# A change to a kernel

A Trainium2 kernel in raw Bass. Each change is traced through the code before it is run; then its result is given, and at the end why.

## The inputs

From the reference program:

~~~python
D_MODEL = 1024
BATCH = 1
SEQ = 256
DEPTH = 2
HEAD_DIM = 64
A_HEADS = 8
A_KV_HEADS = 2
B_GROUPS = ((128, 1), (512, 4), (2048, 16))
B_HEADS_PER_GROUP = 4
B_HEADS = len(B_GROUPS) * B_HEADS_PER_GROUP
GRID_W = 64
ROPE_THETA = 10000.0
Q_BLOCK = 128
N_EXPERTS = 16
N_GROUPS = 4
EXPERTS_PER_GROUP = N_EXPERTS // N_GROUPS
TOP_K = 2
D_EXPERT = 256
LN_EPS = 1e-5
RMS_EPS = 1e-6
DN_ALPHA = (2.0 * DEPTH) ** 0.25
DN_BETA = (8.0 * DEPTH) ** -0.25
A_Q = A_HEADS * HEAD_DIM
A_KV = A_KV_HEADS * HEAD_DIM
B_W = B_HEADS * HEAD_DIM
B_OUT = B_HEADS_PER_GROUP * HEAD_DIM
N_IN = A_Q + 2 * A_KV + 3 * B_W + 2 * D_MODEL
IN_SPLITS = (A_Q, A_Q + A_KV, A_Q + 2 * A_KV, A_Q + 2 * A_KV + B_W,
             A_Q + 2 * A_KV + 2 * B_W, A_Q + 2 * A_KV + 3 * B_W)
CHUNK = 64
N_A_LAYERS = max(1, DEPTH // 2)
N_B_LAYERS = DEPTH - N_A_LAYERS
GLA_HEADS = 4
GLA_DK = D_MODEL // 2 // GLA_HEADS
GLA_DV = D_MODEL // GLA_HEADS
GLA_GATE_RANK = 16
GLA_GATE_TAU = 16.0
DIFF_HEADS = 8
def setup_inputs(seed=0):
    out = dict(first_inputs(seed))
    for name, value in second_inputs(seed + 1).items():
        if name != "x":
            out[name + "_2"] = value
    return out
def setup_inputs(seed=0):
    import zlib
    import numpy as np
    out = dict(_drawn_inputs(seed))
    spreads = {}
    factors = {'b_ada': 3.032,
     'q_norm_g': 8.0,
     'k_norm_g': 8.0,
     'a_b_gate_2': 4.058,
     'a_g_norm_2': 7.878,
     'b_lam_k1_2': 2.88,
     'b_lam_q2_2': 64.0,
     'b_lam_k2_2': 200.0,
     'b_g_sub_2': 22.014,
     'moe_b_group_2': 7.162,
     'moe_b_router_2': 8.0}
    for name, (base, spread) in spreads.items():
        noise = np.random.default_rng([zlib.crc32(name.encode()), seed]).standard_normal(out[name].shape)
        drawn = base * np.exp(spread * noise) if base else spread * noise
        out[name] = jnp.asarray(drawn.astype(out[name].dtype))
    for name, factor in factors.items():
        out[name] = (out[name] * factor).astype(out[name].dtype)
    return out
~~~

## The kernel

This version passes the check below. Parts that the changes do not touch are left out, as marked.

~~~python
import math
from contextlib import ExitStack
import numpy as np
import concourse.bass as bass
from concourse import mybir
F32 = mybir.dt.float32
F32R = mybir.dt.float32r
BF16 = mybir.dt.bfloat16
I32 = mybir.dt.int32
ALU = mybir.AluOpType
ACT = mybir.ActivationFunctionType
AX = mybir.AxisListType.X
# ... lines 13 to 16 left out
KD = D // P
# ... lines 18 to 23 left out
NE = 16
# ... lines 25 to 47 left out
MOE_SLOTS_2 = NE * 3
# ... lines 49 to 62 left out
SLOTS = {}
N_SLOTS = 0
for _name, _n in (
# ... lines 66 to 69 left out
    + [("gla_in", 6), ("gla_out", 2), ("moe2", MOE_SLOTS_2), ("v", 1), ("kvq", 1), ("kvq_rest", 3), ("v_rest", 1), ("diff_out", 2), ("moe3", MOE_SLOTS_2)]
):
    SLOTS[_name] = N_SLOTS
# ... lines 73 to 102 left out
def in_slot(l, b):
    return SLOTS[f"in{l}"] + b + sum(x < b for x in ADA_BEHIND_IN[l])
# ... lines 105 to 113 left out
MOE_NAMES = ("moe0", "moe1", "moe2", "moe3")
def pair_slots(fc):
    return fc + fc // 2
# ... lines 117 to 133 left out
OPEN = {RING: ((SLOTS["moe0"] + 2, SLOTS["in1"]), (SLOTS["moe1"] + 2, N_SLOTS)),
        RING + 1: ((SLOTS["moe0"] + 2, SLOTS["in1"]), (SLOTS["moe1"] + 2, SLOTS["gla_in"]),
                   (SLOTS["moe2"] + 7, SLOTS["v"]), (SLOTS["moe3"] + 7, N_SLOTS)),
        RING + 2: ((SLOTS["gla_in"] + 3, N_SLOTS),),
        RING + 3: ((0, SLOTS["ada0_0"]),),
        RING + 4: ((SLOTS["gla_out"], N_SLOTS),)}
BANKS = RING + len(OPEN)
# ... lines 141 to 154 left out
RING_BANK, RING_ROUND = ring_order()
def first_of_span(s):
    b = RING_BANK[s]
    for first, end in OPEN.get(b, ()):
        if first <= s < end:
            return b not in RING_BANK[first:s]
    return False
def last_in_bank(s):
    return max(q for q in range(s) if RING_BANK[q] == RING_BANK[s])
def nth_round(s):
    return RING_ROUND[s]
def build(nc, x, consts, vecs, cols, rows, ln_vecs, stream, rel_rows, out):
    with ExitStack() as ctx:
# ... lines 168 to 287 left out
        work = [ctx.enter_context(nc.psum_tensor(f"work{i}", [P, W], F32)) for i in range(4)]
# ... lines 289 to 291 left out
        slot_loaded = [sem(f"slot_loaded{i}") for i in range(BANKS)]
# ... lines 293 to 312 left out
        logit_ready, comb_ready = sem("logit_ready"), sem("comb_ready")
# ... lines 314 to 317 left out
        counted, counts_read = sem("counted"), sem("counts_read")
# ... lines 319 to 321 left out
        sel_ready, gathered, xg_by_act, xg_by_dve = (
            sem(n) for n in ("sel_ready", "gathered", "xg_by_act", "xg_by_dve"))
# ... lines 324 to 345 left out
        def slot(s):
            return ring[RING_BANK[s]]
        FREED_BY_JOB = {}
        def slot_free(s):
            if s in FREED_BY_JOB:
                return FREED_BY_JOB[s]
            b = RING_BANK[s]
            return slot_used[b], sum(RING_BANK[q] == b and q not in FREED_BY_JOB for q in range(s + 1))
        @block.gpsimd
        def _(pool):
# ... lines 356 to 363 left out
            pool.wait_ge(slot_loaded[RING_BANK[3]], 16 * nth_round(3))
# ... lines 365 to 370 left out
            pool.wait_ge(slot_loaded[RING_BANK[5]], 16 * nth_round(5))
            pool.dma_start(vec_early, bass.AP(vecs.tensor, 0, [[0, P], [1, N_EARLY_VECS]])).then_inc(tables_loaded, 16)
            pool.dma_start(vec[:, :], bass.AP(vecs.tensor, N_EARLY_VECS, [[0, P], [1, N_VECS - N_EARLY_VECS]]))\
                .then_inc(tables_loaded, 16)
            pool.dma_start(cst[:, N_EARLY:CONST["spare"][0]], consts[:, N_EARLY:CONST["spare"][0]]).then_inc(tables_loaded, 16)
            load_ln(0)
            n_chain, n_done = [0], [0]
            def ada(l, i):
                s = SLOTS[f"ada{i}_{l}"]
                n = ada_before(l) + ada_index(l, i)
                pool.wait_ge(slot_loaded[RING_BANK[s]], 16 * nth_round(s))
                a = ada_acc[:, (n % 2) * W:(n % 2 + 1) * W]
                w = slot(s)[:, :]
                by_k = w.rearrange("p (k n) -> p k n", k=KD)
                pool.tensor_tensor(by_k, by_k, silu_c[:, :, None].to_broadcast([P, KD, W]), ALU.mult).then_inc(pool_chain, 1)
                for half in (SLOT // 2, SLOT // 4):
                    pool.wait_ge(pool_chain, n_chain[0] + 1)
                    n_chain[0] += 1
                    pool.tensor_tensor(w[:, 0:half], w[:, 0:half], w[:, half:2 * half], ALU.add).then_inc(pool_chain, 1)
                n_chain[0] += 1
                pool.wait_ge(pool_chain, n_chain[0])
                pool.wait_ge(ada_used, n - 1)
                layer, piece = ADA_IN_MIXER[l][ada_index(l, i)]
                late = piece in ADA_LATE
                done, count = (pool_chain, n_chain) if late else (ada_by_pool, n_done)
                pool.tensor_tensor(a, w[:, 0:W], w[:, W:2 * W], ALU.add).then_inc(done, 1)
                count[0] += 1
                pool.wait_ge(done, count[0])
                if late:
                    i = ADA_LATE.index(piece)
                    row_at = slice(96 * i, 96 * i + 1)
                    pool.wait_ge(rows_loaded, 16 * 7)
                    pool.tensor_tensor(a[row_at, :], a[row_at, :], early[row_at, layer * W:(layer + 1) * W], ALU.add)\
                        .then_inc(pool_chain, 1)
                    n_chain[0] += 1
                    pool.wait_ge(pool_chain, n_chain[0])
                    pool.tensor_copy(LATE_HI[:, i, :], a).then_inc(pool_chain, 1)
                    n_chain[0] += 1
                    pool.wait_ge(pool_chain, n_chain[0])
                    pool.tensor_tensor(ada_lo[:, (n % 2) * W:(n % 2 + 1) * W], a, LATE_HI[:, i, :], ALU.subtract).then_inc(ada_by_pool, 1)
                    n_done[0] += 1
                    pool.wait_ge(ada_by_pool, n_done[0])
                pool.memset(scrap[:, n:n + 1], 0.0).then_inc(slot_used[RING_BANK[s]], 1)
            def low_part(number):
                pool.wait_ge(x_hi_ready, TT * number + 1)
                pool.tensor_tensor(X_LO[:, 0, :], XN[:, 0, :], X_HI[:, 0, :], ALU.subtract).then_inc(x_lo_ready, 1)
            pool.wait_ge(act_chain, 1)
            for l in range(DEPTH):
                for i in range(ADA_BY_DVE[l], len(ADA_IN_MIXER[l]) - len(ADA_BEHIND_IN[l])):
                    ada(l, i)
                low_part(l)
# ... lines 422 to 432 stand in the diff
            C = Counts()
            J = Jobs()
            acc_groups = [0]
            pe.wait_ge(first_loaded, 16 * N_FIRST)
            pe.wait_ge(consts_set, 2)
            transposed_jobs = []
            def part_transposed(k):
                if transposed_jobs and k % 2 == 0:
                    pe.wait_ge(*transposed_jobs.pop(0))
            def natural(dst, src, w, c0, n, t, last=None, ks=range(KD)):
                for k in ks:
                    part_transposed(k)
                    ins = pe.matmul(dst, src[:, k, t * P:(t + 1) * P], w[:, k, c0:c0 + n],
                                    start=k == 0, stop=k == KD - 1)
                if last is not None:
                    ins.then_inc(last, 1)
            def natural_by_parity(dst, w, c0, n, r, last=None):
                tokens = HT.rearrange("p k (i r) -> p k r i", r=2)
                for k in range(KD):
                    ins = pe.matmul(dst, tokens[:, k, r, :], w[:, k, c0:c0 + n], start=k == 0, stop=k == KD - 1)
                if last is not None:
                    ins.then_inc(last, 1)
            def flipped(dst, src, w, c0, last=None, ks=KD, k0=0, n=P):
                for k in range(ks):
                    part_transposed(k)
                    ins = pe.matmul(dst, w[:, k, c0:c0 + n], src[:, k0 + k, :], start=k == 0, stop=k == ks - 1)
                if last is not None:
                    ins.then_inc(last, 1)
                return ins
            def begin():
                j = J.take()
                if j >= 4:
                    pe.wait_ge(bank_drained[j % 4], nth(j - 4))
                return j, work[j % 4], bank_filled[j % 4]
            def weights(s):
                pe.wait_ge(slot_loaded[RING_BANK[s]], 16 * nth_round(s))
                return slot(s)[:, :].rearrange("p (k n) -> p k n", k=KD)
            def flip_tokens(t, banks=None):
                for half in range(2):
                    pe.wait_ge(xn_ready, C.seen(xn_ready))
                    bank = banks[half] if banks else acc[t + 2 * half]
                    for k in range(4):
                        c = (4 * half + k) * P
                        ins = pe.transpose(bank[:, k * P:(k + 1) * P], XN[:, t, c:c + P], ident)
                    ins.then_inc(xt_flipped, 1)
            def flip_rows(t, half, ready):
                sums, count = ready
                pe.wait_ge(sums, count + 2 * t + half + 1)
# ... lines 481 to 504 left out
            def project_out(name, src, ready, columns, sum_rows=False):
                for t in range(TT):
                    for n in range(2):
                        w = weights(SLOTS[name] + n)
                        if t:
# ... lines 510 to 519 left out
                            release_by_sum(SLOTS[name] + n, 2 * t + n + 1)
# ... lines 521 to 529 left out
                    if k % 4 == 0:
                        pe.wait_ge(raw_taken, C.seen(raw_taken))
                    g = 32 * (k % 4)
                    ins = pe.matmul(work[0][g:g + 32, t * P:(t + 1) * P], ROUTE_W[:, k, :], HT[:, k, t * P:(t + 1) * P],
                                    start=k < 4, stop=k >= 4)
                ins.then_inc(parts_summed, 1)
            def fold_part(n, t):
                pe.wait_ge(parts_by_act, C.seen(parts_by_act))
                pe.matmul(work[1 + t][:, 0:n], PARTS[:, t * P:(t + 1) * P], const("fold")[:, 0:n],
                          start=True, stop=True).then_inc(logits_summed, 1)
            def route_logits(n, ready, between=None):
                flip_rows(1, 1, ready)
                route_part(1)
                fold_part(n, 1)
                if between is not None:
                    between()
            def wait_acc_free():
                if acc_groups[0]:
                    pe.wait_ge(acc_drained, 4 * acc_groups[0])
            def moe(number, fc):
                rest = REST[number]
                s0, per_pair = SLOTS[MOE_NAMES[number]], pair_slots(fc)
                ks = KD // fc
                before_pairs, before_jobs = PAIRS * number, 8 * number
                pe.wait_ge(chosen_ready, C.seen(chosen_ready))
                pe.wait_ge(tables_loaded, 16 * 3)
                pe.wait_ge(consts_set, 3)
                bank = work[2]
                pe.matmul(bank[:, 0:2 * NE], before_h[:, :], chosen_h[:, :], start=True, stop=False)
                pe.matmul(bank[:, NE:2 * NE], ones_h[:, :], CHOSEN[:, 0, :], start=False, stop=True).then_inc(counted, 1)
                pe.matmul(work[1][:, 0:NE], ones_h[:, :], CHOSEN[:, 0, :], start=True, stop=False)
                pe.matmul(work[1][:, 0:NE], ones_h[:, :], CHOSEN[:, 1, :], start=False, stop=True).then_inc(counted, 1)
                if number < DEPTH:
                    pe.wait_ge(late_drained, len(ADA_LATE) * (number + 1))
                def gather(double, kk, bank):
                    pe.wait_ge(sel_ready, 4 * number + double + 1)
                    parts = [(x_part, t) for x_part in (X_HI, X_LO) for t in range(TT)]
                    steps = [(k, n) for k in range(2) for n in range(4)]
                    first = double == 0 and kk == 0
                    if first:
                        steps = [(k, n) for k in range(2) for n in range(3)] + [(k, 3) for k in range(2)]
                    for i, (k, n) in enumerate(steps):
                        if first and i == 6:
                            pe.wait_ge(x_lo_ready, TT * (number + 1))
                        x_part, t = parts[n]
                        c = (2 * kk + k) * P
                        ins = pe.matmul(bank[:, k * 4 * CAP:(k + 1) * 4 * CAP], x_part[:, t, c:c + P],
                                        SEL[:, t, double * 4 * CAP:(double + 1) * 4 * CAP], start=n == 0 and not (first and k), stop=n == 3 and (k == 1 or not first))
# ... lines 578 to 587 stand in the diff
                    pe.wait_ge(xg_by_dve, n)
                def up(p):
                    banks = [work[0], work[3 if p % 2 else 1]]
                    tokens = XG[p // 2 % 2]
                    if 0 < p < PAIRS - 1:
                        wait_gathered(p)
                    if p % 2:
                        pe.wait_ge(back_ready, 4 * number + p // 2 + 1)
                    if p == 2:
                        pe.wait_ge(comb_slot_ready, 2 * number + 2)
                    for q in range(fc):
                        if p == 0 and q == fc - 1:
                            pe.wait_ge(comb_ready, number + 1)
                            pe.wait_ge(xg_by_act, 8 * number + 2)
                            sum_combs(0, 2, work[2])
                        s = s0 + p * per_pair + q
                        pe.wait_ge(slot_loaded[RING_BANK[s]], 16 * nth_round(s))
# ... lines 605 to 614 stand in the diff
                                    ins = pe.matmul(banks[half][e * CAP:(e + 1) * CAP, :], tokens[:, k, at:at + CAP],
                                                    w[:, kk, e, half * W:(half + 1) * W], start=k == 0, stop=k == KD - 1)
                        ins.then_inc(slot_used[RING_BANK[s]], 1)
                def spread_places(b):
                    for i in range(2):
                        for t in range(TT):
                            at = (2 * b + i) * 2 * CAP
                            ins = pe.transpose(work[3][:, i * T + t * P:i * T + (t + 1) * P],
                                               SEL_F[:, t, at:at + 2 * CAP], ident)
                    ins.then_inc(place_spread, 1)
                def sum_combs(first, last, bank):
                    for p in range(first, last):
                        for t in range(TT):
                            ins = pe.matmul(bank[:, p * 2 * NE:(p + 1) * 2 * NE], SEL[:, t, p * 2 * CAP:(p + 1) * 2 * CAP],
                                            COMB_PARTS[:, t, :], start=t == 0, stop=t == TT - 1)
                    ins.then_inc(comb_summed, 1)
                def flip_act(p):
                    pe.wait_ge(act_ready, before_pairs + p + 1)
                    for f in range(fc):
                        ins = pe.transpose(work[0][:, f * P:(f + 1) * P], ACTS[:, f * P:(f + 1) * P], ident)
                    ins.then_inc(act_flipped, 1)
                def scatter(p, ns=range(2)):
                    for n in ns:
                        pe.wait_ge(y_lo_ready, 2 * (before_pairs + p) + n + 1)
                        for t in range(TT):
                            for part in (Y_HI, Y_LO):
                                ins = pe.matmul(acc[2 * n + t][:, :], BACK[:, p, t * P:(t + 1) * P], part[:, n, :],
                                                start=p == 0 and part is Y_HI, stop=p == PAIRS - 1 and part is Y_LO)
                            if p == PAIRS - 1:
                                ins.then_inc(acc_filled, 1)
                def down(p):
                    banks = [work[3], work[2]] if p % 2 else [work[1], work[2]]
                    if p < PAIRS - 2:
                        wait_gathered(p + 1)
                    if p % 2 == 0:
                        spread_places(p // 2)
                    pe.wait_ge(act_t_ready, before_pairs + p + 1)
                    if p == 1:
                        sum_combs(2, PAIRS, work[1])
                    def part(w, n, f, i):
                        for e in range(2):
                            ins = pe.matmul(banks[n][e * CAP:(e + 1) * CAP, :], ACTT[:, f * P + e * CAP:f * P + (e + 1) * CAP],
                                            w[:, i, e, n * W:(n + 1) * W], start=f == 0, stop=f == fc - 1)
                        return ins
                    for d in range(fc // 2):
                        s = s0 + p * per_pair + fc + d
                        pe.wait_ge(slot_loaded[RING_BANK[s]], 16 * nth_round(s))
                        w = slot(s)[:, :].rearrange("p (f e n) -> p f e n", f=2, e=2)
                        if d < fc // 2 - 1:
# ... lines 664 to 672 left out
                        ins.then_inc(slot_used[RING_BANK[s]], 1)
                def all_tokens():
                    steps = 2 * fc
# ... lines 676 to 696 left out
                    with pe.Fori(0, PAIRS * steps) as i:
                        pe.wait_ge(rest["loaded"], i * (16 * (2 * fc + 1)) + 16 * (2 * fc + 1))
# ... lines 699 to 709 left out
                for p in range(PAIRS):
# ... lines 711 to 713 left out
                    if p < PAIRS - 2:
# ... lines 715 to 720 left out
                        for h in range(2):
                            gather(p // 2 + 1, p % 2 * 2 + h, banks[h])
# ... lines 723 to 788 left out
            s = SLOTS["ada_first"]
# ... lines 790 to 801 left out
            for l in range(DEPTH):
# ... lines 803 to 848 left out
                def gate(i):
                    s = SLOTS[f"gate{i // 2}_{l}"]
# ... lines 851 to 927 left out
                for kk in range(3):
                    j, bank, filled = begin()
                    for k in range(2):
                        for t in range(TT):
                            c = (2 * kk + k) * P
# ... lines 933 to 982 left out
                sa, sbb = SLOTS[f"pa{l}"], SLOTS[f"pb{l}"]
                pe.wait_ge(slot_loaded[RING_BANK[sa]], 16 * nth_round(sa))
                pe.wait_ge(slot_loaded[RING_BANK[sbb]], 16 * nth_round(sbb))
                wa = slot(sa)[:, :].rearrange("p (k n) -> p k n", k=4)
                wb = slot(sbb)[:, 0:2 * D].rearrange("p (k n) -> p k n", k=2)
                for c in range(KD):
                    j, bank, filled = begin()
                    ins = flipped(bank[:, 0:T], OUTT, wa, c * P, ks=4)
                    if c == KD - 1:
                        ins.then_inc(slot_used[RING_BANK[sa]], 1)
# ... lines 993 to 1003 left out
            s = SLOTS["gla_in"]
# ... lines 1005 to 1073 left out
            def flip_gla(t, kk):
                for k in range(2):
                    c = (2 * kk + k) * P
                    ins = pe.transpose(acc[kk][:, k * T + t * P:k * T + (t + 1) * P], XN[:, t, c:c + P], ident)
# ... lines 1078 to 1098 left out
            for kk in range(KD // 2):
                flip_gla(0, kk)
            gate_half(5, 1, 1, job)
            for kk in range(KD // 2):
                if kk % 2 == 0:
                    pe.wait_ge(gla_ready, 2 + kk // 2)
                flip_gla(1, kk).then_inc(gla_flipped, 1)
            transposed_jobs.extend((gla_mt_ready, kk + 1) for kk in range(KD // 2))
# ... lines 1107 to 1113 left out
            def head_pair_half(p, half):
                s = SLOTS["kvq_rest"] + p - 1 if p else SLOTS["kvq"]
                weights(s)
                two_flipped(s, half * T, last_use=half == 1)
            def values_half(b, t):
                s = SLOTS["v_rest" if b else "v"]
# ... lines 1120 to 1151 left out
            def flip_half(i):
                jobs = [begin() for _ in range(2)]
                for t in range(TT):
                    pe.wait_ge(half_ready, 2 * i + t + 1)
                    for kk, (j, bank, filled) in enumerate(jobs):
                        for k in range(2):
                            c = (4 * i + 2 * kk + k) * P
# ... lines 1159 to 1162 left out
            def out_half(n, t, half, ks=None):
                w = weights(SLOTS["diff_out"] + n)
# ... lines 1165 to 1228 left out
            for t in range(TT):
                for n in range(2):
                    if t:
# ... lines 1232 to 1241 left out
                        release_by_sum(SLOTS["diff_out"] + n, 2 * t + n + 1)
# ... lines 1243 to 1248 left out
        def _(sp):
# ... lines 1250 to 1252 left out
            sp.dma_start(slot(0)[:, :], stream[0, :, :]).then_inc(slot_loaded[RING_BANK[0]], 16)
            sp.dma_start(X, x.rearrange("(t p) d -> p t d", p=P)).then_inc(inputs_loaded, 16)
            sp.dma_start(slot(1)[:, :], stream[1, :, :]).then_inc(slot_loaded[RING_BANK[1]], 16)
            sp.dma_start(slot(2)[:, :], stream[2, :, :]).then_inc(slot_loaded[RING_BANK[2]], 16)
            def load_rel_bias():
                sp.wait_ge(rel_stored, 16)
                sp.wait_ge(*slot_free(max(s for s in range(SLOTS["v"]) if RING_BANK[s] == RING + 1)))
# ... lines 1260 to 1264 left out
            for s in range(N_FIRST, N_SLOTS):
                b = RING_BANK[s]
# ... lines 1267 to 1270 left out
                elif first_of_span(s):
                    sp.wait_ge(acc_filled, 4 * (2 * sum(s >= SLOTS[name] for name in MOE_NAMES) - 1))
                if nth_round(s) > 1:
                    sp.wait_ge(*slot_free(last_in_bank(s)))
                sp.dma_start(ring[b][:, :], stream[s, :, :]).then_inc(slot_loaded[b], 16)
                if s == SLOTS["kvq"]:
# ... lines 1277 to 1282 left out
        def _(act):
# ... lines 1284 to 1365 left out
            def moe(number, fc, func, scale, shift):
                rest = REST[number]
                s0, per_pair = SLOTS[MOE_NAMES[number]], pair_slots(fc)
# ... lines 1369 to 1376 left out
                def take_gathered(double, kk, bank, job):
                    act.wait_ge(gathered, 16 * number + job + 1)
                    for k in range(2):
                        kd = 2 * kk + k
                        ins = act.activation(XG[double % 2][:, kd, :], bank[:, k * 4 * CAP:(k + 1) * 4 * CAP], ACT.Identity,
                                             bias=shift[:, kd:kd + 1], scale=scale[:, kd:kd + 1])
                    ins.then_inc(xg_by_act, 1)
                def pair(p):
                    s = s0 + p * per_pair + fc - 1
                    act.wait_ge(*slot_free(s))
                    act.activation(SILU[:, 0:fc * P], work[0][:, 0:fc * P], ACT.Silu).then_inc(silu_ready, 1)
                    if p < PAIRS - 2:
                        bank = work[3] if p == 0 else work[1] if p % 2 else work[2]
                        take_gathered(p // 2 + 1, p % 2 * 2, bank, 4 + 2 * p)
                    act.wait_ge(act_flipped, before_pairs + p + 1)
                    act.activation(ACTT[:, 0:fc * P], work[0][:, 0:fc * P], ACT.Copy).then_inc(act_t_ready, 1)
                    banks = [work[3], work[2]] if p % 2 else [work[1], work[2]]
                    if number < DEPTH:
                        act.wait_ge(y_scaled, 2 * (before_pairs + p) + 1)
                    else:
                        act.wait_ge(half_summed, before_pairs + p + 1)
                    act.activation(Y_HI[:, 0, :], banks[0][:, :], ACT.Copy).then_inc(y_hi_ready, 1)
                    if number < DEPTH:
                        act.wait_ge(y_scaled, 2 * (before_pairs + p) + 2)
                    else:
                        act.wait_ge(*slot_free(s0 + (p + 1) * per_pair - 1))
                    act.activation(Y_HI[:, 1, :], banks[1][:, :], ACT.Copy).then_inc(y_hi_ready, 1)
                def all_tokens():
                    steps, ks = 2 * fc, KD // fc
                    for t in range(TT):
                        act.wait_ge(rest["steps_done"], t + 1)
                        for kd in range(KD):
                            ins = act.activation(HT[:, kd, t * P:(t + 1) * P], work[2 + kd // 4][:, kd % 4 * P:(kd % 4 + 1) * P],
                                                 ACT.Identity, bias=shift[:, kd:kd + 1], scale=scale[:, kd:kd + 1])
                        ins.then_inc(rest["comb_spread"], 1)
                    for b in range(PAIRS):
                        act.wait_ge(rest["steps_done"], TT + b + 1)
                        act.activation(COMB[:, 2 * b:2 * b + 2, :], work[b % 2][:, :].rearrange("p (a b) -> p a b", a=2),
                                       ACT.Copy).then_inc(rest["comb_spread"], 1)
                    with act.Fori(0, PAIRS) as i:
                        for step in range(steps):
                            e, f = step // fc, step % fc
                            act.wait_ge(rest["steps_done"], i * steps + (TT + PAIRS + step))
                            for q in range(fc):
                                w = stream[bass.ds(i * per_pair + (s0 + q), 1), :, :].rearrange("a p (k n) -> p (a k) n", k=ks)
                                for half, dst in enumerate((ALL_GATE, ALL_UP)):
                                    o = (2 * e + half) * fc * P + f * P
                                    act.dma_start(dst[:, q * ks:(q + 1) * ks, :], w[:, :, o:o + P]).then_inc(rest["loaded"], 16)
                            w = stream[bass.ds(i * per_pair + (s0 + fc + f // 2), 1), :, :].rearrange("a p n -> p (a n)")
                            o = f % 2 * 2 * D + e * D
                            act.dma_start(ALL_DOWN, w[:, o:o + D]).then_inc(rest["loaded"], 16)
                            act.wait_ge(rest["summed"], i * steps + (step + 1))
                            act.activation(ALL_SILU, work[0][:, 0:T], ACT.Silu).then_inc(rest["silu"], 1)
                if func is None:
# ... lines 1431 to 1437 stand in the diff
                take_gathered(0, 2, work[2], 2)
                if func is None:
                    table_for(ACT.Silu)
                for p in range(PAIRS):
                    if p == 4:
                        act.wait_ge(overflow_ready, C.seen(overflow_ready))
                        over = act.value_load(overflow[0:1, 0:1], min_val=0, max_val=1)
                    pair(p)
                with act.If(over == 1):
                    all_tokens()
                table_for(ACT.Sqrt)
            def ada_out(l, n, bank, drained, count):
                part, half = n // 2, n % 2
                if part % 3 == 2:
                    act.activation(GAIN[:, part // 3, half * W:half * W + T], bank[:, 0:T], ACT.Copy).then_inc(ada_used, 1)
                    act.activation(GAIN[:, part // 3, half * W + T:(half + 1) * W], bank[:, T:W],
                                   ACT.Copy).then_inc(drained, 1)
                    return
                last_ada[0] = (drained, count)
                o = (2 * (part // 3) + part % 3) * KD + 4 * half
                b, _ = COLS[f"b_ada{l}"]
                for c in range(4):
                    ins = act.activation(mod_col[:, o + c:o + c + 1], bank[:, c:c + 1], ACT.Identity,
                                         bias=col_at(b + 4 * n + c, 1))
                    if c == 0:
                        ins.then_inc(ada_used, 1)
                ins.then_inc(drained, 1)
                if part % 3:
                    act.wait_ge(drained, count)
                    act.activation(mod_col[:, o:o + 4], mod_col[:, o:o + 4], ACT.Identity, bias=const("one")).then_inc(act_chain, 1)
                    C.made(act_chain)
            def ada_after_in(l, b):
                for (layer, n), at in zip(ADA_IN_MIXER[l], ADA_SUMMED_AFTER_IN[l]):
                    if at != b:
                        continue
                    j = J.take()
                    act.wait_ge(bank_filled[j % 4], nth(j))
                    ada_out(layer, n, work[j % 4], bank_drained[j % 4], nth(j))
            fills = [0]
            def fill():
                i = fills[0]
                fills[0] += 1
                act.wait_ge(fill_filled[i % 3], i // 3 + 1)
                return acc[i % 3], fill_drained[i % 3], i // 3 + 1
            def ada_take(s, n):
                bank, drained, _ = fill()
                a = ada_acc[:, (n % 2) * W:(n % 2 + 1) * W]
                act.activation(a[:, 0:T], bank[:, 0:T], ACT.Copy).then_inc(slot_used[RING_BANK[s]], 1)
# ... lines 1486 to 1488 left out
            s = SLOTS["ada_first"]
# ... lines 1490 to 1500 left out
            for l in range(DEPTH):
# ... lines 1502 to 1531 left out
                def gate(i):
                    if l == 0 and i == 0:
                        for s in range(N_SLOTS):
                            if RING_BANK[s] == RING + 3:
# ... lines 1536 to 1540 left out
                    else:
                        s = SLOTS[f"gate{i // 2}_{l}"]
                        act.activation(SIG[:, 2 * i, :], bank[:, 0:T], ACT.Copy).then_inc(slot_used[RING_BANK[s]], 1)
# ... lines 1544 to 1657 left out
            for kk in range(KD // 2):
                act.wait_ge(gla_flipped, kk + 1)
                for k in range(2):
                    kd = 2 * kk + k
                    ins = act.activation(MT[:, kd, :], acc[kk][:, k * T:(k + 1) * T], ACT.Copy, scale=col_at(o + kd, 1))
# ... lines 1663 to 1717 left out
            for kk in range(2):
                copy_out(**pairs(MT[:, 2 * kk:2 * kk + 2, :]), scale=lam[:, 4:5])
# ... lines 1720 to 1726 left out
            for kk in range(2, 4):
                copy_out(**pairs(MT[:, 2 * kk:2 * kk + 2, :]), scale=lam[:, 4:5])
# ... lines 1729 to 1734 left out
        def _(dve):
# ... lines 1736 to 1941 left out
            def combine(scores, divisor):
# ... lines 1943 to 1957 left out
                dve.tensor_tensor(COMB_PARTS[:, :, NE:2 * NE], route_comb, COMB_PARTS[:, :, 0:NE], ALU.subtract).then_inc(comb_ready, 1)
                dve.wait_ge(comb_ready, C.made(comb_ready))
# ... lines 1960 to 1984 left out
                dve.tensor_tensor(el, logits[:, :, 4:20],
                                         vector_(f"b_router{l}")[:, None, :].to_broadcast([P, TT, NE]), ALU.add).then_inc(dve_chain, 1)
                dve.wait_ge(dve_chain, C.made(dve_chain))
                ranks(by_group(rank), by_group(el), TT * 4)
                choose(rank, gl)
            def before_exps():
                dve.tensor_reduce(top_g, gl, AX, ALU.max).then_inc(dve_chain, 1)
                dve.wait_ge(dve_chain, C.made(dve_chain))
                dve.tensor_tensor(ex[:, :, 0:4], gl, top_g[:, :, None].to_broadcast([P, TT, 4]), ALU.subtract).then_inc(dve_chain, 1)
                dve.wait_ge(dve_chain, C.made(dve_chain))
                dve.tensor_reduce(top_e.rearrange("p t g -> p (t g)"), by_group(el), AX, ALU.max).then_inc(dve_chain, 1)
                dve.wait_ge(dve_chain, C.made(dve_chain))
                for t in range(TT):
                    ins = dve.tensor_tensor(ex[:, t, 4:20].rearrange("p (g e) -> p g e", g=4), el[:, t].rearrange("p (g e) -> p g e", g=4),
                                            top_e[:, t, :, None].to_broadcast([P, 4, 4]), ALU.subtract)
                ins.then_inc(logit_ready, 1)
                C.made(logit_ready)
            def combine_second():
                dve.wait_ge(exp_ready, C.seen(exp_ready))
                dve.tensor_reduce(top_g, ex[:, :, 0:4], AX, ALU.add).then_inc(dve_chain, 1)
                dve.wait_ge(dve_chain, C.made(dve_chain))
                combine(ex[:, :, 4:20], top_g)
            def experts(number, fc, scale, shift, before_combine, combine_now, between=()):
                rest = REST[number]
                before_pairs = PAIRS * number
                dve.wait_ge(counted, 2 * number + 1)
                place, chosen = rt(13), CHOSEN
                dve.scalar_tensor_tensor(place, work[2][:, 0:TT * NE].rearrange("p (t n) -> p t n", t=TT), 1.0, chosen,
                                         ALU.add, ALU.mult).then_inc(dve_chain, 1)
                dve.wait_ge(dve_chain, C.made(dve_chain))
                top = route[:, 7 * 32 + 16:7 * 32 + 17]
                def select(d):
                    dve.tensor_tensor(SEL[:, :, d * 4 * CAP:(d + 1) * 4 * CAP].rearrange("p t (e n) -> p t e n", e=4),
                                      place[:, :, 4 * d:4 * d + 4, None].to_broadcast([P, TT, 4, CAP]),
                                      const("place")[:, None, None, :].to_broadcast([P, TT, 4, CAP]),
                                      ALU.is_equal).then_inc(sel_ready, 1)
                def take_gathered(double, kk, bank, job):
                    dve.wait_ge(gathered, 16 * number + job + 1)
                    for k in range(2):
                        kd = 2 * kk + k
                        ins = dve.tensor_scalar(XG[double % 2][:, kd, :], bank[:, k * 4 * CAP:(k + 1) * 4 * CAP],
                                                scale[:, kd:kd + 1], shift[:, kd:kd + 1], ALU.mult, ALU.add)
                    ins.then_inc(xg_by_dve, 1)
                select(0)
                low_part(number)
                dve.wait_ge(counted, 2 * number + 2)
                dve.tensor_reduce(top, work[1][:, 0:NE], AX, ALU.max).then_inc(counts_read, 1)
                dve.wait_ge(counts_read, number + 1)
# ... lines 2033 to 2039 stand in the diff
                take_gathered(0, 3, work[3], 3)
                combine_now()
                def slot_combs(first, last, bank):
                    half = 1 if first else 0
                    dve.wait_ge(comb_summed, 2 * number + half + 1)
                    for e in range(2):
                        a = e * CAP
                        src = bank[a:a + CAP, first * 34:last * 34].rearrange("p (a b) -> p a b", b=34)
                        ins = dve.tensor_reduce(comb_slot[a:a + CAP, first:last], src[:, :, e:e + NE + 1:NE], AX, ALU.add)
                    ins.then_inc(comb_slot_ready, 1)
                    dve.wait_ge(comb_slot_ready, 2 * number + half + 1)
                def backs(b):
                    dve.wait_ge(place_spread, 4 * number + b + 1)
                    dve.tensor_copy(BACK[:, 2 * b:2 * b + 2, :], work[3][:, :].rearrange("p (a b) -> p a b", a=2))\
                       .then_inc(back_ready, 1)
                def pair(p):
                    up = work[0][:, F_1:2 * F_1] if fc * P == F_1 else work[3 if p % 2 else 1][:, :]
                    dve.wait_ge(silu_ready, before_pairs + p + 1)
                    dve.scalar_tensor_tensor(ACTS[:, 0:fc * P], SILU[:, 0:fc * P], comb_slot[:, p:p + 1], up,
                                             ALU.mult, ALU.mult).then_inc(act_ready, 1)
                    if p < PAIRS - 2:
                        bank = work[2] if p == 0 or p % 2 else work[3]
                        take_gathered(p // 2 + 1, p % 2 * 2 + 1, bank, 4 + 2 * p + 1)
                    if p % 2 == 0:
                        backs(p // 2)
                    if p == 1:
                        slot_combs(2, PAIRS, work[1])
                    banks = [work[3], work[2]] if p % 2 else [work[1], work[2]]
                    for n in range(2):
                        if number < DEPTH:
                            if n == 0:
                                dve.wait_ge(half_summed, before_pairs + p + 1)
                            else:
                                dve.wait_ge(*slot_free(SLOTS[MOE_NAMES[number]] + (p + 1) * pair_slots(fc) - 1))
                            dve.tensor_tensor(banks[n][:, :], banks[n][:, :], GAIN[:, 1, n * W:(n + 1) * W], ALU.mult)\
                               .then_inc(y_scaled, 1)
                            dve.wait_ge(y_scaled, 2 * (before_pairs + p) + n + 1)
                        dve.wait_ge(y_hi_ready, 2 * (before_pairs + p) + n + 1)
                        dve.tensor_tensor(Y_LO[:, n, :], banks[n][:, :], Y_HI[:, n, :], ALU.subtract).then_inc(y_lo_ready, 1)
                def all_tokens():
                    steps = 2 * fc
                    over_comb = rt(8)
                    for t in range(TT):
                        dve.tensor_tensor(XN[:, t, :], X_HI[:, t, :], X_LO[:, t, :], ALU.add).then_inc(rest["rest_ready"], 1)
                    dve.tensor_scalar(over_comb, place, CAP + 0.5, None, ALU.is_gt).then_inc(rest["product"], 1)
                    dve.wait_ge(rest["product"], 1)
                    dve.tensor_tensor(over_comb, over_comb, route_comb, ALU.mult).then_inc(rest["rest_ready"], 1)
                    dve.wait_ge(rest["comb_spread"], TT + PAIRS)
                    with dve.Fori(0, PAIRS) as i:
                        for step in range(steps):
                            e = step // fc
                            dve.wait_ge(rest["silu"], i * steps + (step + 1))
                            if number < DEPTH:
                                dve.wait_ge(rest["loaded"], i * (steps * 16 * (2 * fc + 1)) + (step + 1) * 16 * (2 * fc + 1))
# ... lines 2094 to 2112 left out
            def ada(s, n, layer=None, split=None):
                dve.wait_ge(slot_loaded[RING_BANK[s]], 16 * nth_round(s))
# ... lines 2115 to 2124 left out
                dve.memset(scrap[:, n:n + 1], 0.0).then_inc(slot_used[RING_BANK[s]], 1)
# ... lines 2126 to 2151 left out
            for l in range(DEPTH):
# ... lines 2153 to 2167 left out
                    dve.tensor_copy(before_h[:, :], const("before"))
# ... lines 2169 to 2239 left out
                for i in range(ADA_BY_DVE[l]):
                    ada(SLOTS[f"ada{i}_{l}"], ada_before(l) + ada_index(l, i))
# ... lines 2242 to 2524 left out
def kernel(**inputs):
# ... lines 2526 to 2533 left out
    def put_pairs(gate, up, down):
        fc = gate.shape[2] // P
        ks = KD // fc
        for e in range(0, NE, 2):
            for q in range(fc):
                put(np.concatenate([m[e + i][k * P:(k + 1) * P] for k in range(q * ks, (q + 1) * ks)
                                    for i in range(2) for m in (gate, up)], 1))
            for d in range(0, fc, 2):
# ... lines 2542 to 2613 left out
~~~

## The check

Each version is built for the chip and then run in the instruction-level simulator with its race detector on. The run must end, and the outputs must be finite and agree with the reference within bounds. A version can fail by a data race, a semaphore race, a deadlock, NaN or inf, wrong values, a read of memory that it has not written, or a refusal by the build. The simulator fills memory that was never written with NaN and refuses most reads of bytes that still belong to an earlier tile.

## Change 1, to the kernel above

~~~diff
--- before.py
+++ after.py
@@ -422,11 +422,15 @@
                 load_ln(2 * l + 1)
                 if l == 0:
                     load_ln(2)
+            def await_slot(s):
+                pool.wait_ge(slot_loaded[RING_BANK[s]], 16 * nth_round(s))
             load_ln(4)
             low_part(2)
+            await_slot(SLOTS["moe2"] + MOE_SLOTS_2 - 1)
             load_ln(5)
             load_ln(6)
             low_part(3)
+            await_slot(SLOTS["moe3"] + MOE_SLOTS_2 - 1)
             load_ln(7)
         @block.tensor
         def _(pe):
@@ -578,10 +582,8 @@
                     ins.then_inc(gathered, 1)
                 pe.wait_ge(x_hi_ready, TT * (number + 1))
                 pe.wait_ge(x_lo_ready, TT * number + 1)
-                for kk in range(KD // 2):
-                    if kk == 1:
-                        pe.wait_ge(counts_read, number + 1)
-                    gather(0, kk, work[kk])
+                for kk in range(2):
+                    gather(0, kk, work[2 + kk])
                 def wait_gathered(p):
                     n = 8 * number + 2 + p
                     pe.wait_ge(xg_by_act, n)
@@ -605,10 +607,13 @@
                         w = slot(s)[:, :].rearrange("p (k e n) -> p k e n", k=ks, e=2)
                         for kk in range(ks):
                             k = q * ks + kk
+                            if p == 0 and k in (2, 4):
+                                pe.wait_ge(xg_by_act if k == 2 else xg_by_dve, 8 * number + 1)
+                                gather(0, k // 2 + 1, work[1 + k // 2])
                             if p == 0 and k % 2 == 0:
                                 pe.wait_ge(xg_by_dve if k // 2 % 2 else xg_by_act, 8 * number + k // 4 + 1)
                                 if k == 0:
-                                    pe.wait_ge(xg_by_dve, 8 * number + 1)
+                                    pe.wait_ge(counts_read, number + 1)
                             for half in range(2 * fc * P // W):
                                 for e in range(2):
                                     at = (p % 2 * 2 + e) * CAP
@@ -1431,7 +1436,7 @@
                     table_for(ACT.Exp)
                 else:
                     table_for(ACT.Silu)
-                take_gathered(0, 0, work[0], 0)
+                take_gathered(0, 0, work[2], 0)
                 if func is None:
                     act.wait_ge(logit_ready, C.seen(logit_ready))
                     act.activation(route_exp, route_exp, ACT.Exp).then_inc(exp_ready, 1)
@@ -2033,7 +2038,7 @@
                 select(1)
                 select(2)
                 before_combine()
-                take_gathered(0, 1, work[1], 1)
+                take_gathered(0, 1, work[3], 1)
                 select(3)
                 dve.tensor_scalar(overflow[:, :], top, CAP + 0.5, None, ALU.is_gt).then_inc(overflow_ready, 1)
                 C.made(overflow_ready)
~~~

### Trace

1. Hunks in order.
 - Pool: `await_slot` is defined. Waits on `slot_loaded` for the last slots of moe2 and moe3 are added before `load_ln(5)` and `load_ln(7)`.
 - PE `moe`: four up-front gathers (kk 0..3 into work[0..3], with `counts_read` waited before kk=1) become two: kk=0 into work[2], kk=1 into work[3].
 - PE `up(0)`: at k=2, wait `xg_by_act` and gather kk=2 into work[2]. At k=4, wait `xg_by_dve` and gather kk=3 into work[3]. The k=0 wait on `xg_by_dve` becomes one on `counts_read`.
 - ACT: job 0 is read from work[2].
 - DVE: job 1 is read from work[3].

2. Pool waits. Could Pool block something that the moe2 tail needs? The last moe2 slot is SLOTS["moe2"] + 47. SP loads it after `slot_free(last_in_bank(s))`, plus for some span starts an `acc_filled` wait. Those come from earlier consumption of the ring. `low_part(2)`, which feeds `x_lo_ready` for moe2, stays ahead of the wait, and so does `load_ln(4)`. What waits on `load_ln(5)` is among the left-out lines, but no printed moe2 line needs it. The moe3 wait follows `low_part(3)` in the same way. `slot_loaded` is compared with 16 * `nth_round(s)`, one DMA per round of a bank, and a later load of that bank waits until the slot is used, so no two of its loads are in flight together. Nothing printed closes a cycle here.

3. Gather kk=0 into work[2]. Is the earlier content still being read? The counts matmul writes `bank[:, 0:2 * NE]` in work[2], and DVE reads it into `place`. DVE then waits on `dve_chain` before `select(0)` increments `sel_ready`. The gather begins with `pe.wait_ge(sel_ready, 4 * number + double + 1)`. The read is therefore complete before the overwrite.

4. Gather kk=1 into work[3]. The removed `counts_read` wait used to precede every gather after kk=0, the former work[3] gather included. The bank that the instruction incrementing `counts_read` reads is work[1], in `dve.tensor_reduce(top, work[1][:, 0:NE], ...)`. The printed routing code writes work[0], and work[1 + t] with t in 0..1, so work[3] is not among its banks. Its last job before the MoE is in left-out lines; for numbers 0 and 1 `late_drained` is also waited. No conflict can be shown.

5. up(0) at k=0 writes work[0], and work[1] too when two halves exist. ACT no longer reads gathered tokens from work[0], and DVE no longer reads them from work[1]. The reader left in work[1] is the `top` reduction, and `pe.wait_ge(counts_read, number + 1)` closes that. work[0] was read by ACT for `PARTS`, which precedes `fold_part` through `parts_by_act`.

6. XG arrival. Are all k values waited for? For k=0, `xg_by_act` 8n+1; k=2, `xg_by_dve` 8n+1; k=4, `xg_by_act` 8n+2; k=6, `xg_by_dve` 8n+2. These match takes 0, 1, 2 and 3 in order. The work[2] rewrite at k=2 waits for ACT's take 0, and the work[3] rewrite at k=4 waits for DVE's take 1. Data and banks line up. The double-0 gathers use start only at k=0, n=0, which clears the whole bank's bits as the Trainium skill states for `first_mm`; the k=1 half (columns 4*CAP onward) then overwrites where its bits are clear.

7. Loop by hand, the wider MoE. MOE_SLOTS_2 = 48, and `pair_slots(fc)` = fc + fc // 2. With 8 pairs, 6 slots per pair means fc = 4 and ks = 8/4 = 2. Then q=0 covers k 0,1; q=1 covers k 2,3 (gather 2); q=2 covers k 4,5 (gather 3); q=3 covers k 6,7. At q = fc-1 = 3, before its matmuls, PE waits for `comb_ready` and for `xg_by_act` 8n+2, then runs `sum_combs(0, 2, work[2])`. Both gathers were issued earlier, so DVE can pass take 3 and reach `combine_now()`. This shape proceeds.

8. Loop by hand, the first program's MoE. D_EXPERT = 256, so fc = 256/128 = 2, and ks = 4. The line `up = work[0][:, F_1:2 * F_1] if fc * P == F_1` fits the single half 2*2*128//512 = 1. Here q=0 covers k 0..3, with gather kk=2 at k=2. Then q=1 is already q = fc-1, and covers k 4..7. The order inside q=1 is: first `if p == 0 and q == fc - 1: pe.wait_ge(comb_ready, number + 1)`, then `xg_by_act` 8n+2, `sum_combs`, the slot wait, and only then the kk loop, whose k=4 trip issues `gather(0, 3, work[3])`.

9. Is `comb_ready` produced without gather 3? It comes from `combine`. In `experts` the DVE order is: `before_combine()`, `take_gathered(0, 1, work[3], 1)`, `select(3)`, overflow, `take_gathered(0, 3, work[3], 3)`, `combine_now()`. The take of job 3 opens with `dve.wait_ge(gathered, 16 * number + 4)`. For number 0 that is 4. By then PE has issued gathers 0, 1 and 2, so `gathered` stands at 3. DVE stands at 4, and PE stands at `comb_ready` >= 1, whose increment lies in `combine_now()` behind DVE's wait. Each queue is in order for its waits, so neither moves.

10. Could ACT or a callback break the ring? ACT's take of job 2 needs `gathered` 3 and completes, so `xg_by_act` reaches 2; that wait is not the blocker. The callables passed as `before_combine` and `combine_now` for the first program are in left-out lines. If its `combine` ran inside `before_combine`, DVE would finish it before take 1 and the ring would open. The parameter names, and the second program's split into `before_exps` (which produces `logit_ready`) and `combine_second` (which calls `combine`), place the combining call in `combine_now`. Before the change this was harmless, as all four gathers preceded `up(0)`.

11. Remaining places. `sum_combs(0, 2, work[2])` waits for ACT's take 2, so its bank is free. In `pair(0)`, ACT takes from work[3] and DVE from work[2], jobs 4 and 5; those gathers follow `up(0)`. The `16 * number` numbering still has four double-0 jobs in order. No further fault appears.

12. Weighing. The bank moves and XG waits hold. The order of the last-quarter `comb_ready` wait against the newly delayed gather 3 holds for fc = 4, but closes a PE–DVE cycle for fc = 2, in the first MoE, on every schedule. The one reservation is the unseen callback of the first program. The forecast is a hang at moe0, PE waiting on `comb_ready` and DVE on `gathered`.

Verdict before the run: it deadlocks (chance of passing: 17 in 100).

### Result

The version deadlocked.

~~~text
DeadlockException: Deadlock detected!
simulate(): machine quiescent with 25 timeline(s) still parked — deadlock:
  core 0 I-1109: parked on SemWait { wait: SyncWait { sync_type: semaphore, id: 168, ant_name: Some("comb_ready"), wait_mode: sem_ge_imm, wait_value: Some(1), wait_reg: None }, receive_overhead_ns: 12 }
  core 0 I-139: parked on SemWait { wait: SyncWait { sync_type: semaphore, id: 136, ant_name: Some("ln_used"), wait_mode: sem_ge_imm, wait_value: Some(2), wait_reg: None }, receive_overhead_ns: 8 }
  core 0 I-5831: parked on SemWait { wait: SyncWait { sync_type: semaphore, id: 112, ant_name: Some("slot_used3"), wait_mode: sem_ge_imm, wait_value: Some(3), wait_reg: None }, receive_overhead_ns: 0 }
  core 0 I-6492: parked on SemWait { wait: SyncWait { sync_type: semaphore, id: 112, ant_name: Some("slot_used3"), wait_mode: sem_ge_imm, wait_value: Some(3), wait_reg: None }, receive_overhead_ns: 8 }
[cut]
~~~

## Trying a fix

Steps 8 and 9 found it: core 0 I-1109 is parked on comb_ready with wait_value 1, the wait at `q == fc - 1`, ahead of gather 3, which the DVE needs before `combine_now()`. The list is cut before any wait on `gathered`. The repair tried here issues gather 3 before that wait in both MoE widths.

~~~diff
--- before.py
+++ after.py
@@ -599,8 +599,4 @@
                         pe.wait_ge(comb_slot_ready, 2 * number + 2)
                     for q in range(fc):
-                        if p == 0 and q == fc - 1:
-                            pe.wait_ge(comb_ready, number + 1)
-                            pe.wait_ge(xg_by_act, 8 * number + 2)
-                            sum_combs(0, 2, work[2])
                         s = s0 + p * per_pair + q
                         pe.wait_ge(slot_loaded[RING_BANK[s]], 16 * nth_round(s))
@@ -611,4 +607,8 @@
                                 pe.wait_ge(xg_by_act if k == 2 else xg_by_dve, 8 * number + 1)
                                 gather(0, k // 2 + 1, work[1 + k // 2])
+                            if p == 0 and k == KD - 2:
+                                pe.wait_ge(comb_ready, number + 1)
+                                pe.wait_ge(xg_by_act, 8 * number + 2)
+                                sum_combs(0, 2, work[2])
                             if p == 0 and k % 2 == 0:
                                 pe.wait_ge(xg_by_dve if k // 2 % 2 else xg_by_act, 8 * number + k // 4 + 1)
~~~

At k = 6 gather 3 has been issued for fc = 2 and for fc = 4, so the DVE passes take 3 and reaches `combine_now()`. The combine sums still run once per MoE, still wait for ACT's take of work[2], and interrupt only accumulations in other banks. They now follow the last up slot's load wait, which needs no combine result. The remaining risk is a left-out consumer or a fault hidden behind the first hang, such as the Pool waits; a pass is likely. Chance of passing: 83 in 100.

The patched version passed the check.

The pass confirms that issuing gather 3 before the wait on `comb_ready` breaks the cycle; the patched version was not run on a chip. The patch cures the fault and keeps the late gathers, the bank moves and the Pool waits. It gives up the earlier place of `sum_combs(0, 2, work[2])`, which now follows the last up slot's load wait and, for fc = 2, also the matmuls of k = 4 and 5; for fc = 4 it followed those matmuls already. Issuing gather 3 just ahead of the old wait would, by the code, also break the cycle.

## Why change 1 failed

The deciding rule comes from the code: an engine's waits block in program order, so a producer behind an unsatisfied wait never signals. Before the change all four gathers preceded `up(0)`, which protected these lines.

A chip would hang as well: the waits are unsatisfiable, which the Trainium skill's page on debugging hangs lists as a cause of kernel hangs.

The trace in hindsight. The forecast was right, by the right cause. Steps 8 and 9 decided it, and they hold.

Step 6 is false where it says "The double-0 gathers use start only at k=0, n=0". With `start=n == 0 and not (first and k)`, that holds for kk = 0 alone; kk 1 to 3 start at n = 0 for both k. This does no harm, since the k = 0 group is finished by then.

Step 10 rested on left-out callbacks and inferred the combine's place from names. The unmet wait and the pass of the patched version, which moved only PE lines, support that inference. The trace named no second fault, and the run of the patched version showed none.

To carry over. When up-front producer work is moved into a consumer loop, check every wait already in that loop against the new issue point, for each loop shape (here fc = 2 as well as fc = 4), and follow what the other engine does before it signals.
